# A change to a kernel

A Trainium2 kernel in Tile for eight cores. Each change is traced through the code before it is run; then its result is given, and at the end why.

## The inputs

From the reference program:

~~~python
D_MODEL = 2048
BATCH = 1
SEQ = 1024
DEPTH = 1
D_MIX = D_MODEL
D_HGRN = D_MIX // 2
D_GLA = D_MIX - D_HGRN
HGRN_DK = 128
HGRN_HEADS = D_HGRN // HGRN_DK
HGRN_DV = D_HGRN // HGRN_HEADS
GLA_HEADS = 4
GLA_DK_TOTAL = D_GLA // 2
GLA_DK = GLA_DK_TOTAL // GLA_HEADS
GLA_DV = D_GLA // GLA_HEADS
GLA_GATE_RANK = 16
GLA_GATE_TAU = 16.0
PLE_DIM = 256
CHUNK = 64
EPS = 1e-6
IN_SPLITS = [D_HGRN, D_HGRN, D_HGRN, D_HGRN,
             GLA_DK_TOTAL, GLA_DK_TOTAL, D_GLA, D_GLA,
             GLA_GATE_RANK]
D_IN = sum(IN_SPLITS)
kernel_name = "hgrn2_gla_parallel_heads_ple"
_drawn_inputs = setup_float32
def setup_float32(seed: int = 0) -> dict:
    key = jax.random.key(0)
    ks = jax.random.split(key, 16)
    f32 = jnp.float32
    nrm = lambda k, shape, s: (jax.random.normal(k, shape, f32) * s)
    gain = lambda k, shape: 1.0 + 0.02 * jax.random.normal(k, shape, f32)
    return {
        "x": jax.random.normal(ks[0], (BATCH, SEQ, D_MODEL), f32),
        "p": jax.random.normal(ks[1], (DEPTH, BATCH, SEQ, PLE_DIM), f32),
        "norm_mix_w": gain(ks[2], (DEPTH, D_MODEL)),
        "w_in": nrm(ks[3], (DEPTH, D_MODEL, D_IN), D_MODEL ** -0.5),
        "hgrn_lb": nrm(ks[4], (DEPTH + 1, D_HGRN), 0.1),
        "gla_gate_w2": nrm(ks[5], (DEPTH, GLA_GATE_RANK, GLA_DK_TOTAL), GLA_GATE_RANK ** -0.5),
        "gla_gate_b": nrm(ks[6], (DEPTH, GLA_DK_TOTAL), 0.01),
        "hgrn_norm_w": gain(ks[7], (DEPTH, D_HGRN)),
        "gla_norm_w": gain(ks[8], (DEPTH, D_GLA)),
        "w_out": nrm(ks[9], (DEPTH, D_MIX, D_MODEL), D_MIX ** -0.5),
        "ple_proj": nrm(ks[10], (DEPTH, PLE_DIM, D_MODEL), PLE_DIM ** -0.5),
        "ple_norm_w": gain(ks[11], (DEPTH, D_MODEL)),
        "ple_gate_norm_w": gain(ks[12], (DEPTH, D_MODEL)),
        "ple_gate_w": nrm(ks[13], (DEPTH, D_MODEL, D_MODEL), D_MODEL ** -0.5),
        "ple_gate_b": nrm(ks[14], (DEPTH, D_MODEL), 0.01),
        "final_norm_w": gain(ks[15], (D_MODEL,)),
    }
def setup_float32(seed=0):
    import zlib
    import numpy as np
    out = dict(_drawn_inputs(seed))
    spreads = {}
    factors = {'norm_mix_w': 3.28,
     'hgrn_lb': 8.0,
     'gla_gate_b': 30.002,
     'hgrn_norm_w': 86.989,
     'gla_norm_w': 91.462,
     'ple_norm_w': 200.0,
     'ple_gate_norm_w': 64.0,
     'ple_gate_b': 200.0,
     'final_norm_w': 20.712}
    for name, (base, spread) in spreads.items():
        noise = np.random.default_rng([zlib.crc32(name.encode()), seed]).standard_normal(out[name].shape)
        drawn = base * np.exp(spread * noise) if base else spread * noise
        out[name] = __import__('jax').numpy.asarray(drawn.astype(out[name].dtype))
    for name, factor in factors.items():
        out[name] = (out[name] * factor).astype(out[name].dtype)
    return out
def setup_inputs():
    return {k: jnp.asarray(v).astype(jnp.bfloat16) for k, v in setup_float32(0).items()}
~~~

## The kernel

This version passes the check below.

~~~python
from contextlib import ExitStack
import numpy as np
from concourse import bass, mybir
from concourse.libnrt import PhysicalAddress, get_dma_mask_from_physical, logical_to_physical_core_id
from concourse.kernels.custom_comms.operand import DstId, remote_transfer
BF = mybir.dt.bfloat16
F32 = mybir.dt.float32
U16 = mybir.dt.uint16
ACT = mybir.ActivationFunctionType
OP = mybir.AluOpType
AX = mybir.AxisListType
POOL = mybir.EngineType.Pool
SP = mybir.EngineType.SP
DVE = mybir.EngineType.DVE
PEE = mybir.EngineType.PE
RG = [list(range(8))]
D = 2048
KT = 16
EPS = 1e-6
SCALE = 128.0 ** -0.5
LEVELS = (2, 4, 8, 16, 32, 64)
T = 512
def input_shard_spec():
    return {}
def core_of(arm, r):
    pd = logical_to_physical_core_id(arm.logical - arm.logical % 8 + r, arm.node_id_4, trn_type="TRN2")
    return PhysicalAddress.from_phys(pd), get_dma_mask_from_physical(int(arm) % 128, pd)
def level_masks():
    j = np.arange(128)[:, None]
    i = np.arange(128)[None, :]
    ms = [((j // 2 == i // 2) & (j <= i))]
    for m in (2, 4, 8):
        ms.append((j // (2 * m) == i // (2 * m)) & (j % (2 * m) < m) & (i % (2 * m) >= m))
    return np.stack([m.astype(np.float32) for m in ms], 1)
def halves(t, m):
    v = t.rearrange("p (n two m) -> p n two m", two=2, m=m)
    return v[:, :, 0, :], v[:, :, 1, :]
def kernel(tc, ins, outs):
    nc = tc.nc
    V, S, G, PE = nc.vector, nc.scalar, nc.gpsimd, nc.tensor
    x, out, w_in = ins["x"][0], outs[0][0], ins["w_in"][0]
    pid = nc.partition_id()
    half = pid // 4
    hg = pid % 4
    with (
        tc.sbuf_pool(name="big", bufs=1) as big,
        tc.sbuf_pool(name="one", bufs=1) as one,
        tc.sbuf_pool(name="two", bufs=2) as two,
        tc.psum_pool(name="pacc", bufs=3) as pacc,
        tc.psum_pool(name="ptp", bufs=2) as ptp,
        tc.psum_pool(name="psc", bufs=3) as psc,
        ExitStack() as order,
    ):
        def acc(shape=(128, 512), dt=F32):
            return pacc.tile(list(shape), dt, name="acc", tag="acc")
        def tps(shape, dt=BF):
            return ptp.tile(list(shape), dt, name="tp", tag="tp")
        def scb(shape=(128, 4, 128), dt=F32):
            return psc.tile(list(shape), dt, name="sc", tag="sc")
        WH, WG, GAT = 0, 32768, 32768 + 25088
        wf, wq, wi, wz = [big.tile([128, KT, 256], BF, name=f"wh{i}", offset=WH + 8192 * i) for i in range(4)]
        gv = big.tile([128, KT, 272], BF, name="gv", offset=WG)
        gkw = big.tile([128, KT, 128], BF, name="gkw", offset=WG + 8704)
        gqw = big.tile([128, KT, 128], BF, name="gqw", offset=WG + 12800)
        gz = big.tile([128, KT, 256], BF, name="gz", offset=WG + 16896)
        xt = [big.tile([128, D], BF, name=f"xt{i}", offset=GAT + 4096 * i) for i in range(4)]
        xs = [big.tile([128, D], BF, name=f"xs{i}", offset=GAT + 16384 + 4096 * i) for i in range(2)]
        idf = big.tile([128, 128], F32, name="idf", offset=GAT + 24576)
        mkf = big.tile([128, 512], F32, name="mkf", offset=GAT + 25088)
        po = big.tile([128, 4, 256], BF, name="po", offset=GAT + 27136)
        scr = big.tile([128, 1024], BF, name="scr", offset=GAT + 29184)
        UT = GAT + 32768
        uT = big.tile([128, KT, T], BF, name="uT", offset=UT)
        def wload(dst, col, n):
            nc.sync.dma_start(out=dst, in_=w_in[:, bass.ds(col, n)].rearrange("(k p) c -> p k c", p=128))
        def xload(i):
            nc.sync.dma_start(out=xt[i][:], in_=x[bass.ds(half * 512 + i * 128, 128), :])
        ident_d = nc.inline_tensor(np.eye(128, dtype=np.float32), name="ident_f32")
        masks_d = nc.inline_tensor(level_masks().reshape(128, 512), name="masks_f32")
        warm = one.tile([1, 8], F32, name="warm")
        V.memset(warm[:], 0.0)
        S.activation(out=warm[:], in_=warm[:], func=ACT.Silu)
        xload(0)
        nc.scalar.dma_start(out=idf[:], in_=ident_d[:, :])
        rows = one.tile([16, 2, 128], BF, name="rows")
        w2 = one.tile([16, 128], BF, name="w2")
        def row(i, n, ap):
            nc.sync.dma_start(out=rows[i:i + n, 1, :], in_=ap.rearrange("(a p) -> a p", p=128))
        nc.scalar.dma_start(out=rows[:, 0, :], in_=ins["norm_mix_w"][0].rearrange("(a p) -> a p", p=128))
        wload(gv[:, :, 0:256], hg * 256 + 5120, 256)
        nc.sync.dma_start(out=gv[:, :, 256:272], in_=w_in[:, 7168:7184].rearrange("(k p) c -> p k c", p=128))
        xload(1)
        xload(2)
        xload(3)
        wload(wf[:], hg * 256 + 1024, 256)
        for a in range(2):
            row(4 + 2 * a, 2, ins["hgrn_lb"][a, bass.ds(hg * 256, 256)])
        row(8, 2, ins["hgrn_norm_w"][0, bass.ds(hg * 256, 256)])
        row(10, 2, ins["gla_norm_w"][0, bass.ds(hg * 256, 256)])
        row(12, 1, ins["gla_gate_b"][0, bass.ds(hg * 128, 128)])
        row(0, 4, ins["ple_gate_norm_w"][0, bass.ds(hg * 512, 512)])
        nc.sync.dma_start(out=w2[:], in_=ins["gla_gate_w2"][0, :, bass.ds(hg * 128, 128)])
        wload(wq[:], hg * 256, 256)
        wload(gkw[:], hg * 128 + 4608, 128)
        wload(gqw[:], hg * 128 + 4096, 128)
        nc.sync.dma_start(out=mkf[:], in_=masks_d[:, :])
        wload(wi[:], hg * 256 + 2048, 256)
        wload(wz[:], hg * 256 + 3072, 256)
        wload(gz[:], hg * 256 + 6144, 256)
        nc.sync.dma_start(out=po[:], in_=ins["p"][0, 0, bass.ds(half * 512, 512), :].rearrange("(b p) c -> p b c", p=128))
        plw = one.tile([128, 2, 512], BF, name="plw")
        nc.sync.dma_start(out=plw[:], in_=ins["ple_proj"][0, :, bass.ds(hg * 512, 512)].rearrange("(k p) c -> p k c", p=128))
        pnw = one.tile([128, 512], BF, name="pnw")
        nc.sync.dma_start(out=pnw[:], in_=ins["ple_norm_w"][0:1, bass.ds(hg * 512, 512)].to_broadcast((128, 512)))
        mhalf = one.tile([128, 4], F32, name="mhalf")
        G.memset(mhalf[:], -0.5)
        def rsqrt_into(dst, src):
            G.tensor_tensor(out=dst, in0=src, in1=mhalf[:, 0:src.shape[1]], op=OP.pow)
        ident = one.tile([128, 128], BF, name="ident")
        V.tensor_copy(out=ident[:], in_=idf[:])
        prf = one.tile([128, 32], F32, name="prf")
        def params(i, n):
            prp = tps((128, 16))
            PE.transpose(prp[:, 0:n], rows[0:n, i, :], ident[0:n, 0:n])
            V.tensor_copy(out=prf[:, 16 * i:16 * i + n], in_=prp[:, 0:n])
        params(0, 16)
        nmw, pgw, gb1 = prf[:, 0:16], prf[:, 16:20], prf[:, 28:29]
        vH = one.tile([128, 4, 256], BF, name="vH")
        vG = one.tile([128, 4, 256], BF, name="vG")
        sz = one.tile([128, 4, 512], BF, name="sz")
        st = one.tile([128, 4, 4], F32, name="st")
        def token_proj(i, w, c, n):
            ps = acc((128, n))
            for k in range(KT):
                PE.matmul(ps[:], lhsT=uT[:, k, i * 128:(i + 1) * 128], rhs=w[:, k, c:c + n], start=(k == 0), stop=(k == KT - 1))
            return ps
        def make_u(i):
            s_ = st[:, i, :]
            S.activation(out=scr[:], in_=xt[i][:, 0:1024], func=ACT.Square, accum_out=s_[:, 0:1])
            if i == 0:
                V.scalar_tensor_tensor(out=xs[1][:, 0:1024], in0=xt[i][:, 1024:2048], scalar=1.0, in1=xt[i][:, 1024:2048], op0=OP.mult, op1=OP.mult, accum_out=s_[:, 1:2])
            else:
                S.activation(out=scr[:], in_=xt[i][:, 1024:2048], func=ACT.Square, accum_out=s_[:, 1:2])
            V.tensor_add(out=s_[:, 2:3], in0=s_[:, 0:1], in1=s_[:, 1:2])
            V.tensor_scalar(out=s_[:, 2:3], in0=s_[:, 2:3], scalar1=1.0 / D, scalar2=EPS, op0=OP.mult, op1=OP.add)
            rsqrt_into(s_[:, 3:4], s_[:, 2:3])
            V.tensor_scalar(out=xs[i % 2][:], in0=xt[i][:], scalar1=s_[:, 3:4], scalar2=None, op0=OP.mult)
            for q2 in range(2):
                tp = scb((128, 8, 128), BF)
                for a in range(8):
                    k = q2 * 8 + a
                    PE.transpose(tp[:, a, :], xs[i % 2][:, k * 128:(k + 1) * 128], ident[:])
                V.tensor_tensor(out=uT[:, q2 * 8:q2 * 8 + 8, i * 128:(i + 1) * 128], in0=tp[:], in1=nmw[:, q2 * 8:q2 * 8 + 8, None].to_broadcast((128, 8, 128)), op=OP.mult)
        with tc.manual_schedule(engines={DVE, POOL}):
            for i in range(4):
                make_u(i)
        glr = one.tile([128, 4, 16], BF, name="glr")
        for i in range(4):
            ps = token_proj(i, gv, 0, 272)
            S.copy(out=vG[:, i, :], in_=ps[:, 0:256])
            S.copy(out=glr[:, i, :], in_=ps[:, 256:272])
        params(1, 13)
        dl = one.tile([128, 2], F32, name="dl")
        V.tensor_sub(out=dl[:], in0=prf[:, 20:22], in1=prf[:, 22:24])
        lb = one.tile([128, 2], F32, name="lb")
        S.activation(out=lb[:], in_=dl[:], func=ACT.Tanh, scale=0.5)
        V.tensor_scalar(out=lb[:], in0=lb[:], scalar1=0.5, scalar2=0.5, op0=OP.mult, op1=OP.add)
        c0 = one.tile([128, 2], F32, name="c0")
        V.tensor_scalar(out=c0[:], in0=lb[:], scalar1=0.5, scalar2=0.5, op0=OP.mult, op1=OP.add)
        c1 = one.tile([128, 2], F32, name="c1")
        V.tensor_scalar(out=c1[:], in0=lb[:], scalar1=-0.5, scalar2=0.5, op0=OP.mult, op1=OP.add)
        c1n = one.tile([128, 2], F32, name="c1n")
        V.tensor_scalar(out=c1n[:], in0=lb[:], scalar1=0.5, scalar2=-0.5, op0=OP.mult, op1=OP.add)
        nws = one.tile([128, 4], F32, name="nws")
        V.tensor_scalar(out=nws[:, 0:2], in0=prf[:, 26:28], scalar1=SCALE, scalar2=None, op0=OP.mult)
        V.tensor_scalar(out=nws[:, 2:4], in0=prf[:, 24:26], scalar1=SCALE, scalar2=None, op0=OP.mult)
        mk = one.tile([128, 4, 128], U16, name="mk")
        G.tensor_copy(out=mk[:].rearrange("p a b -> p (a b)"), in_=mkf[:])
        Kz = [[one.tile([128, T], BF, name=f"kz{i}{j}") for j in range(2)] for i in range(2)]
        for a in Kz:
            for b in a:
                G.memset(b[:], 0.0)
        Ab = [one.tile([128, 4, 128], BF, name=f"Ab{i}") for i in range(3)]
        for a in Ab:
            G.memset(a[:], 0.0)
        Qi = [one.tile([128, T], BF, name=f"Qi{i}") for i in range(3)]
        Sl = big.tile([128, 4, 512], F32, name="Sl", offset=WH + 16384)
        Sb = one.tile([128, 3, 512], BF, name="Sb")
        Sf = [one.tile([128, 256], BF, name=f"Sf{i}") for i in range(2)]
        Sin = [one.tile([128, 256], BF, name=f"Sin{i}") for i in range(2)]
        for s_ in Sin:
            G.memset(s_[:], 0.0)
        Pc = one.tile([128, 3, 4], F32, name="Pc")
        OFF = (256, 384, 0)
        DV = (128, 128, 256)
        def t16(name, bufs=2):
            return two.tile([128, T], BF, name=name, tag=name, bufs=bufs)
        def t32(name, bufs=2):
            return two.tile([128, T], F32, name=name, tag=name, bufs=bufs)
        def feat_proj(w, c):
            ps = acc()
            for k in range(KT):
                PE.matmul(ps[:], lhsT=w[:, k, c:c + 128], rhs=uT[:, k, :], start=(k == 0), stop=(k == KT - 1))
            return ps
        def ladder(hd, q, k, F, E, kz):
            kev, kod = Kz[kz]
            R = t32("R", 3)
            r = {}
            f0, f1 = halves(F[:], 1)
            r0, r1 = halves(R[:], 1)
            q0, q1 = halves(q[:], 1)
            k0, k1 = halves(k[:], 1)
            Q1 = t16("Q1")
            a0, a1 = halves(Q1[:], 1)
            G.memset(r1, 1.0)
            G.tensor_copy(out=halves(kev[:], 1)[0], in_=k0)
            G.tensor_copy(out=halves(kod[:], 1)[1], in_=k1)
            S.copy(out=a0, in_=q0)
            S.copy(out=r0, in_=f1)
            E.tensor_tensor(op=OP.mult, out=a1, in0=q1, in1=f1)
            E.tensor_tensor(op=OP.mult, out=f1, in0=f1, in1=f0)
            for m in LEVELS:
                X = t16(f"X{m}")
                x0, x1 = halves(X[:], m)
                f0, f1 = halves(F[:], m)
                r0, r1 = halves(R[:], m)
                q0, q1 = halves(q[:], m)
                k0, k1 = halves(k[:], m)
                n = T // (2 * m)
                E.tensor_tensor(op=OP.mult, out=x0, in0=k0, in1=r0)
                E.tensor_tensor(op=OP.mult, out=x1, in0=q1, in1=f1)
                E.tensor_tensor(op=OP.mult, out=r0, in0=r0, in1=f1[:, :, m - 1:m].to_broadcast((128, n, m)))
                E.tensor_tensor(op=OP.mult, out=f1, in0=f1, in1=f0[:, :, m - 1:m].to_broadcast((128, n, m)))
                r[m] = X
            Ks = t16("Ks")
            E.tensor_tensor(op=OP.mult, out=Ks[:], in0=k[:], in1=R[:])
            E.tensor_tensor(op=OP.mult, out=Qi[hd][:], in0=q[:], in1=F[:])
            E.tensor_copy(out=Pc[:, hd, 0:3], in_=F[:].rearrange("p (c t) -> p c t", t=128)[:, 0:3, 127])
            r.update(kev=kev, kod=kod, Q1=Q1, q=q, Ks=Ks, F=F)
            return r
        def state_gen(hd, r):
            dv = DV[hd]
            v = (vH[:, :, 0:128], vH[:, :, 128:256], vG[:])[hd]
            o = OFF[hd]
            kp = tps((128, 4, 128))
            for c in range(4):
                PE.transpose(kp[:, c, :], r["Ks"][:, c * 128:(c + 1) * 128], ident[:])
            kT = two.tile([128, 4, 128], BF, name="kT", tag="kT")
            S.copy(out=kT[:], in_=kp[:])
            yield
            yield
            for c2 in range(0, 4, 512 // dv):
                sp = scb((128, 512 // dv, dv))
                for c in range(c2, c2 + 512 // dv):
                    PE.matmul(sp[:, c - c2, :], lhsT=kT[:, c, :], rhs=v[:, c, :], start=True, stop=True)
                for c in range(c2, c2 + 512 // dv):
                    if c == 0:
                        V.tensor_copy(out=Sl[:, 0, o:o + dv], in_=sp[:, 0, :])
                    else:
                        V.scalar_tensor_tensor(out=Sl[:, c, o:o + dv], in0=Sl[:, c - 1, o:o + dv], scalar=r["F"][:, c * 128 + 127:c * 128 + 128], in1=sp[:, c - c2, :], op0=OP.mult, op1=OP.add)
                yield
            S.copy(out=Sf[0][:, o - 256:o - 256 + dv] if hd < 2 else Sf[1][:], in_=Sl[:, 3, o:o + dv])
            for c in (1, 2):
                V.tensor_mul(out=Pc[:, hd, c:c + 1], in0=Pc[:, hd, c:c + 1], in1=Pc[:, hd, c - 1:c])
        def carry(hd):
            o, dv = OFF[hd], DV[hd]
            si = Sin[1][:] if hd == 2 else Sin[0][:, o - 256:o - 256 + dv]
            for c in range(3):
                V.scalar_tensor_tensor(out=Sb[:, c, o:o + dv], in0=si, scalar=Pc[:, hd, c:c + 1], in1=Sl[:, c, o:o + dv], op0=OP.mult, op1=OP.add)
        def score_gen(hd, r):
            A = Ab[hd]
            ch = [slice(c * 128, (c + 1) * 128) for c in range(4)]
            for i, m in enumerate((1, 2, 4, 8)):
                ps = scb()
                for c in range(4):
                    if m == 1:
                        PE.matmul(ps[:, c, :], lhsT=r["kev"][:, ch[c]], rhs=r["Q1"][:, ch[c]], start=True, stop=False)
                        PE.matmul(ps[:, c, :], lhsT=r["kod"][:, ch[c]], rhs=r["q"][:, ch[c]], start=False, stop=True)
                    else:
                        PE.matmul(ps[:, c, :], lhsT=r[m][:, ch[c]], rhs=r[m][:, ch[c]], start=True, stop=True)
                V.copy_predicated(out=A[:], mask=mk[:, i:i + 1, :].to_broadcast((128, 4, 128)), data=ps[:])
                yield
            for m in (16, 32, 64):
                ps = scb()
                for c in range(4):
                    PE.matmul(ps[:, c, :], lhsT=r[m][:, ch[c]], rhs=r[m][:, ch[c]], start=True, stop=True)
                for b in range(0, 128, 2 * m):
                    S.copy(out=A[b:b + m, :, b + m:b + 2 * m], in_=ps[b:b + m, :, b + m:b + 2 * m])
                yield
        def feat_gen(w, c, done):
            ps = acc()
            for k in range(KT):
                PE.matmul(ps[:], lhsT=w[:, k, c:c + 128], rhs=uT[:, k, :], start=(k == 0), stop=(k == KT - 1))
                yield
            done(ps)
        def token_gen(i, w, n, done):
            ps = acc((128, n))
            for k in range(KT):
                PE.matmul(ps[:], lhsT=uT[:, k, i * 128:(i + 1) * 128], rhs=w[:, k, 0:n], start=(k == 0), stop=(k == KT - 1))
                yield
            done(ps)
        def weave(main, side=(), every=4):
            side = iter(side)
            for n, _ in enumerate(main):
                if n % every == every - 1:
                    next(side, None)
            for _ in side:
                pass
        def part(main, side, every):
            for n, _ in enumerate(main):
                if n % every == every - 1:
                    next(side, None)
        order.enter_context(tc.manual_schedule(engines={PEE}))
        glrT = one.tile([16, T], BF, name="glrT")
        gF = t32("F", 3)
        def gate_gen():
            glrT_p = tps((16, T))
            for i in range(4):
                PE.transpose(glrT_p[:, i * 128:(i + 1) * 128], glr[:, i, :], ident[:])
            S.copy(out=glrT[:], in_=glrT_p[:])
            yield
            yield
            lg = acc()
            PE.matmul(lg[:], lhsT=w2[:], rhs=glrT[:], start=True, stop=True)
            ab, mx, mn = [big.tile([128, T], F32, name=f"gt{i}", offset=GAT + 2048 * i) for i in range(3)]
            gb1n = one.tile([128, 1], F32, name="gb1n")
            V.tensor_scalar(out=gb1n[:], in0=gb1, scalar1=-1.0, scalar2=None, op0=OP.mult)
            S.activation(out=ab[:], in_=lg[:], func=ACT.Abs, bias=gb1)
            S.activation(out=mx[:], in_=lg[:], func=ACT.Relu, scale=-1.0, bias=gb1n[:])
            S.activation(out=ab[:], in_=ab[:], func=ACT.Exp, scale=-1.0)
            S.activation(out=ab[:], in_=ab[:], func=ACT.Ln, bias=1.0)
            G.tensor_tensor(out=mn[:], in0=mx[:], in1=ab[:], op=OP.add)
            S.activation(out=gF[:], in_=mn[:], func=ACT.Exp, scale=-1.0 / 16.0)
            yield
        pT = one.tile([128, 2, 512], BF, name="pT")
        def pt_gen():
            pT_p = scb((128, 2, 512), BF)
            for a in range(2):
                for b in range(4):
                    PE.transpose(pT_p[:, a, b * 128:(b + 1) * 128], po[:, b, a * 128:(a + 1) * 128], ident[:])
                yield
            S.copy(out=pT[:], in_=pT_p[:])
        Fh = [t32("F", 3) for _ in range(2)]
        kk = [t16("k", 3) for _ in range(3)]
        qq = [t16("q", 3) for _ in range(3)]
        def put_f(hd):
            def done(ps):
                th = t32("R", 3)
                S.activation(out=th[:], in_=ps[:], func=ACT.Tanh, scale=0.5)
                S.activation(out=Fh[hd][:], in_=th[:], func=ACT.Identity, scale=c1[:, hd:hd + 1], bias=c0[:, hd:hd + 1])
                S.activation(out=kk[hd][:], in_=th[:], func=ACT.Identity, scale=c1n[:, hd:hd + 1], bias=c1[:, hd:hd + 1])
            return done
        def put(dst, func=ACT.Copy):
            return lambda ps: S.activation(out=dst, in_=ps[:], func=func)
        weave(feat_gen(wf, 0, put_f(0)), gate_gen(), 4)
        weave(feat_gen(wq, 0, put(qq[0][:], ACT.Silu)))
        lad = {0: ladder(0, qq[0], kk[0], Fh[0], V, 0)}
        weave(feat_gen(gkw, 0, put(kk[2][:])))
        weave(feat_gen(gqw, 0, put(qq[2][:])))
        lad[2] = ladder(2, qq[2], kk[2], gF, G, 1)
        weave(feat_gen(wf, 128, put_f(1)), pt_gen(), 8)
        sg = score_gen(0, lad[0])
        part(feat_gen(wq, 128, put(qq[1][:], ACT.Silu)), sg, 4)
        for i in range(4):
            part(token_gen(i, wi, 256, put(vH[:, i, :])), sg, 4)
        lad[1] = ladder(1, qq[1], kk[1], Fh[1], V, 0)
        Yb = [one.tile([128, 4, 512], BF, name=f"Yb{b}") for b in range(4)]
        Hb = [one.tile([128, 4, 516], U16, name=f"Hb{b}") for b in range(4)]
        Fs = [one.tile([128, 4, 2], U16, name=f"Fs{b}") for b in range(4)]
        gat = [big.tile([128, 8, 512], BF, name=f"gat{b}", offset=GAT + 8192 * b) for b in range(4)]
        with tc.collective(replica_groups=RG, shared_outs=[t[:] for t in (*Sin, *Yb, *Hb, *Fs, *gat)], sems=18) as cc:
            def send_state(i):
                for arm in tc.SwitchCoreId([POOL], n=512):
                    me = arm.logical % 8
                    if me < 4:
                        pa, m = core_of(arm, me + 4)
                        cc.remote_dma(Sin[i][:], Sf[i][:], remote_sem=cc.sems[i], pid=pa.pnc, routing_id=pa.rid, dma_engine_mask=m)
                    else:
                        cc.wait_entry_barrier(synchronizes=[])
                        cc.wait_inc(cc.sems[i], 8, acquire=[Sin[i][:]])
            def share(sem, src, dst):
                for arm in tc.SwitchCoreId([POOL], n=512):
                    me = arm.logical % 8
                    tr = []
                    for d in range(4):
                        pa, m = core_of(arm, me - me % 4 + d)
                        assert m == 0xFFFF
                        tr.append(remote_transfer(dst_ids=[DstId(rid=pa.rid, pnc=pa.pnc)], dma_engine_mask=0xF << (4 * d),
                                                  remote_sem=cc.sems[sem].sem, src=src[:], dst=dst[:, me % 4, :]))
                    cc.remote_dma_fused(tr)
                cc.wait_inc(cc.sems[sem], 16, acquire=[dst[:]])
            wo = big.tile([128, KT, 512], BF, name="wo", offset=WH)
            nc.sync.dma_start(out=wo[:], in_=ins["w_out"][0, :, bass.ds(hg * 512, 512)].rearrange("(k p) c -> p k c", p=128))
            wg_at, wz_at, ut_at = [WG], [WG + 16896], [UT]
            def late(at, shape, dt, name):
                n = int(np.prod(shape[1:])) * (4 if dt == F32 else 2)
                t = big.tile(list(shape), dt, name=name, offset=at[0])
                at[0] += (n + 31) // 32 * 32
                return t
            rot = {}
            def spin(name, dt=BF, n=512, at=None, bufs=2):
                if name not in rot:
                    rot[name] = [0, [late(at or wg_at, (128, n), dt, f"{name}{i}") for i in range(bufs)]]
                r_ = rot[name]
                r_[0] += 1
                return r_[1][r_[0] % len(r_[1])]
            xq = late(wg_at, (128, 4, 512), BF, "xq")
            nc.sync.dma_start(out=xq[:], in_=x[bass.ds(half * 512, 512), bass.ds(hg * 512, 512)].rearrange("(b p) c -> p b c", p=128))
            er = late(wg_at, (128, 4, 512), BF, "er")
            def z_gen(i, w, o):
                return token_gen(i, w, 256, put(sz[:, i, o:o + 256], ACT.Silu))
            weave(z_gen(0, wz, 256), state_gen(0, lad[0]), 4)
            weave(z_gen(0, gz, 0))
            weave(z_gen(1, wz, 256), state_gen(1, lad[1]), 5)
            send_state(0)
            weave(z_gen(1, gz, 0), state_gen(2, lad[2]), 4)
            send_state(1)
            sg = score_gen(1, lad[1])
            part(z_gen(2, wz, 256), sg, 3)
            for _ in sg:
                pass
            for hd in range(2):
                carry(hd)
            weave(score_gen(2, lad[2]))
            carry(2)
            def readout(b):
                o = scb((128, 512))
                bs = slice(b * 128, (b + 1) * 128)
                for n, hd in enumerate((2, 0, 1)):
                    os_ = slice(OFF[hd], OFF[hd] + DV[hd])
                    v = (vH[:, b, 0:128], vH[:, b, 128:256], vG[:, b, :])[hd]
                    if b == 0:
                        s_prev = Sin[1][:] if hd == 2 else Sin[0][:, OFF[hd] - 256:OFF[hd] - 256 + DV[hd]]
                    else:
                        s_prev = Sb[:, b - 1, os_]
                    PE.matmul(o[:, os_], lhsT=Ab[hd][:, b, :], rhs=v, start=(n == 0), stop=False, skip_group_check=True)
                    PE.matmul(o[:, os_], lhsT=Qi[hd][:, bs], rhs=s_prev, start=False, stop=True, skip_group_check=True)
                ss = two.tile([128, 4], F32, name="ss", tag="ss")
                sq = spin("sq")
                for hd in range(3):
                    os_ = slice(OFF[hd], OFF[hd] + DV[hd])
                    S.activation(out=sq[:, os_], in_=o[:, os_], func=ACT.Square, scale=SCALE / DV[hd] ** 0.5, accum_out=ss[:, hd:hd + 1])
                V.tensor_scalar(out=ss[:, 0:3], in0=ss[:, 0:3], scalar1=EPS, scalar2=None, op0=OP.add)
                rs = two.tile([128, 4], F32, name="rs", tag="rs")
                rsqrt_into(rs[:, 0:3], ss[:, 0:3])
                y = spin("y", bufs=4)
                for hd in range(3):
                    os_ = slice(OFF[hd], OFF[hd] + DV[hd])
                    V.scalar_tensor_tensor(out=y[:, os_], in0=o[:, os_], scalar=rs[:, hd:hd + 1], in1=sz[:, b, os_], op0=OP.mult, op1=OP.mult)
                return y
            def send_y(b, y):
                tp = tps((128, 4, 128))
                for j in range(4):
                    PE.transpose(tp[:, j, :], y[:, j * 128:(j + 1) * 128], ident[:])
                ym = spin("ym")
                V.tensor_tensor(out=ym[:].rearrange("p (j t) -> p j t", j=4), in0=tp[:], in1=nws[:, :, None].to_broadcast((128, 4, 128)), op=OP.mult)
                share(2 + b, ym, Yb[b])
            ys = [readout(0)]
            weave(z_gen(2, gz, 0))
            ys.append(readout(1))
            weave(z_gen(3, wz, 256))
            ys.append(readout(2))
            weave(z_gen(3, gz, 0))
            gw = big.tile([128, KT, 512], BF, name="gw", offset=WH + 16384)
            nc.sync.dma_start(out=gw[:], in_=ins["ple_gate_w"][0, :, bass.ds(hg * 512, 512)].rearrange("(k p) c -> p k c", p=128))
            gbb = late(ut_at, (128, 512), BF, "gbb")
            nc.sync.dma_start(out=gbb[:], in_=ins["ple_gate_b"][0:1, bass.ds(hg * 512, 512)].to_broadcast((128, 512)))
            fnw = late(ut_at, (128, 512), BF, "fnw")
            nc.sync.dma_start(out=fnw[:], in_=ins["final_norm_w"][bass.ds(hg * 512, 512)].rearrange("(a d) -> a d", a=1).to_broadcast((128, 512)))
            Hm = [late(ut_at, (128, 516), U16, f"Hm{b}") for b in range(4)]
            def e_batch(b):
                ps = acc()
                for a in range(2):
                    PE.matmul(ps[:], lhsT=pT[:, a, b * 128:(b + 1) * 128], rhs=plw[:, a, :], start=(a == 0), stop=(a == 1))
                sq = spin("sq")
                S.activation(out=sq[:], in_=ps[:], func=ACT.Square, accum_out=Hm[b][:, 514:516].bitcast(F32))
                V.tensor_mul(out=er[:, b, :], in0=ps[:], in1=pnw[:])
            send_y(0, ys[0])
            e_batch(0)
            ys.append(readout(3))
            e_batch(1)
            send_y(1, ys[1])
            e_batch(2)
            send_y(2, ys[2])
            e_batch(3)
            send_y(3, ys[3])
            hf = [late(ut_at, (128, 512), F32, f"hf{b}") for b in range(4)]
            def w_out(b):
                ps = acc()
                for s in range(4):
                    for j in range(4):
                        k = 8 + 2 * s + j if j < 2 else 2 * s + j - 2
                        PE.matmul(ps[:], lhsT=Yb[b][:, s, j * 128:(j + 1) * 128], rhs=wo[:, k, :], start=(s + j == 0), stop=(s + j == 6))
                V.tensor_add(out=hf[b][:], in0=ps[:], in1=xq[:, b, :])
            def share_h(b):
                hb = spin("hb", at=ut_at, bufs=1)
                V.tensor_copy(out=hb[:], in_=hf[b][:])
                sq = spin("sq")
                S.activation(out=sq[:], in_=hf[b][:], func=ACT.Square, accum_out=Hm[b][:, 512:514].bitcast(F32))
                tp = tps((128, 4, 128))
                for j in range(4):
                    PE.transpose(tp[:, j, :], hb[:, j * 128:(j + 1) * 128], ident[:])
                V.tensor_tensor(out=Hm[b][:, 0:512].bitcast(BF).rearrange("p (j t) -> p j t", j=4), in0=tp[:], in1=pgw[:, :, None].to_broadcast((128, 4, 128)), op=OP.mult)
                share(6 + b, Hm[b], Hb[b])
            def gate(b):
                sm = two.tile([128, 4], F32, name="sm", tag="sm")
                sums = Hb[b][:].rearrange("p s f -> p (s f)").bitcast(F32).rearrange("p (s f) -> p f s", s=4)[:, 256:258, :]
                V.reduce_sum(out=sm[:, 0:2], in_=sums, axis=AX.X)
                V.tensor_scalar(out=sm[:, 0:2], in0=sm[:, 0:2], scalar1=1.0 / D, scalar2=EPS, op0=OP.mult, op1=OP.add)
                rsqrt_into(sm[:, 2:4], sm[:, 0:2])
                e2 = spin("e2", at=wz_at)
                V.tensor_scalar(out=e2[:], in0=er[:, b, :], scalar1=sm[:, 3:4], scalar2=0.5, op0=OP.mult, op1=OP.mult)
                ps = acc()
                for s in range(4):
                    for j in range(4):
                        PE.matmul(ps[:], lhsT=Hb[b][:, s, j * 128:(j + 1) * 128].bitcast(BF), rhs=gw[:, 4 * s + j, :], start=(s + j == 0), stop=(s + j == 6))
                return sm, e2, ps
            def gate_out(b, sm, e2, ps):
                lgt = spin("lgt", F32, at=wz_at)
                V.scalar_tensor_tensor(out=lgt[:], in0=ps[:], scalar=sm[:, 2:3], in1=gbb[:], op0=OP.mult, op1=OP.add)
                S.activation(out=lgt[:], in_=lgt[:], func=ACT.Tanh, scale=0.5)
                V.scalar_tensor_tensor(out=lgt[:], in0=lgt[:], scalar=1.0, in1=e2[:], op0=OP.add, op1=OP.mult)
                V.tensor_add(out=hf[b][:], in0=hf[b][:], in1=lgt[:])
                fm = two.tile([128, 2], U16, name="fm", tag="fm")
                sq = spin("sq")
                S.activation(out=sq[:], in_=hf[b][:], func=ACT.Square, accum_out=fm[:].bitcast(F32))
                share(10 + b, fm, Fs[b])
            def finish(b):
                fs = two.tile([128, 2], F32, name="fs", tag="fs")
                V.reduce_sum(out=fs[:, 0:1], in_=Fs[b][:].rearrange("p s f -> p (s f)").bitcast(F32), axis=AX.X)
                V.tensor_scalar(out=fs[:, 0:1], in0=fs[:, 0:1], scalar1=1.0 / D, scalar2=EPS, op0=OP.mult, op1=OP.add)
                rsqrt_into(fs[:, 1:2], fs[:, 0:1])
                om = spin("om", at=wz_at)
                V.scalar_tensor_tensor(out=om[:], in0=hf[b][:], scalar=fs[:, 1:2], in1=fnw[:], op0=OP.mult, op1=OP.mult)
                for arm in tc.SwitchCoreId([POOL, SP], n=512):
                    me = arm.logical % 8
                    pa, m = core_of(arm, 0)
                    cc.remote_dma(gat[b][:, me, :], om[:], remote_sem=cc.sems[14 + b], pid=pa.pnc, routing_id=pa.rid, dma_engine_mask=m)
                    if me == 0:
                        cc.wait_inc(cc.sems[14 + b], 4 * 16 + 4 * 8, acquire=[gat[b][:]])
                        for q in range(2):
                            nc.sync.dma_start(out=out[512 * q + 128 * b:512 * q + 128 * b + 128, :].rearrange("p (r f) -> p r f", f=512), in_=gat[b][:, 4 * q:4 * q + 4, :])
            w_out(0)
            w_out(1)
            share_h(0)
            w_out(2)
            share_h(1)
            w_out(3)
            share_h(2)
            g = gate(0)
            share_h(3)
            for b in range(4):
                gate_out(b, *g)
                if b < 3:
                    g = gate(b + 1)
                finish(b)
~~~

## The check

Each version is built for the chip and then run in the instruction-level simulator with its race detector on. The run must end, and the outputs must be finite and agree with the reference within bounds. A version can fail by a data race, a semaphore race, a deadlock, NaN or inf, wrong values, a read of memory that it has not written, or a refusal by the build. The simulator fills memory that was never written with NaN and refuses most reads of bytes that still belong to an earlier tile. Tile gives a tile its slot at its first write; tiles of one tag take their slots in the order in which the code first writes them, while other ready work may be reordered; a deadlock over slots is found when the kernel is built.

## Change 1, to the kernel above

~~~diff
--- before.py
+++ after.py
@@ -57,7 +57,7 @@
             return ptp.tile(list(shape), dt, name="tp", tag="tp")
         def scb(shape=(128, 4, 128), dt=F32):
             return psc.tile(list(shape), dt, name="sc", tag="sc")
-        WH, WG, GAT = 0, 32768, 32768 + 25088
+        WH, WG, GAT = 0, 32768 + 128, 32768 + 25088 + 128
         wf, wq, wi, wz = [big.tile([128, KT, 256], BF, name=f"wh{i}", offset=WH + 8192 * i) for i in range(4)]
         gv = big.tile([128, KT, 272], BF, name="gv", offset=WG)
         gkw = big.tile([128, KT, 128], BF, name="gkw", offset=WG + 8704)
@@ -69,7 +69,7 @@
         mkf = big.tile([128, 512], F32, name="mkf", offset=GAT + 25088)
         po = big.tile([128, 4, 256], BF, name="po", offset=GAT + 27136)
         scr = big.tile([128, 1024], BF, name="scr", offset=GAT + 29184)
-        UT = GAT + 32768
+        UT = GAT + 32768 + 128
         uT = big.tile([128, KT, T], BF, name="uT", offset=UT)
         def wload(dst, col, n):
             nc.sync.dma_start(out=dst, in_=w_in[:, bass.ds(col, n)].rearrange("(k p) c -> p k c", p=128))
@@ -112,6 +112,7 @@
         nc.sync.dma_start(out=plw[:], in_=ins["ple_proj"][0, :, bass.ds(hg * 512, 512)].rearrange("(k p) c -> p k c", p=128))
         pnw = one.tile([128, 512], BF, name="pnw")
         nc.sync.dma_start(out=pnw[:], in_=ins["ple_norm_w"][0:1, bass.ds(hg * 512, 512)].to_broadcast((128, 512)))
+        G.tensor_scalar(out=pnw[:], in0=pnw[:], scalar1=0.5, scalar2=None, op0=OP.mult)
         mhalf = one.tile([128, 4], F32, name="mhalf")
         G.memset(mhalf[:], -0.5)
         def rsqrt_into(dst, src):
@@ -154,6 +155,8 @@
         with tc.manual_schedule(engines={DVE, POOL}):
             for i in range(4):
                 make_u(i)
+        gw = big.tile([128, KT, 512], BF, name="gw", offset=GAT)
+        nc.sync.dma_start(out=gw[:], in_=ins["ple_gate_w"][0, :, bass.ds(hg * 512, 512)].rearrange("(k p) c -> p k c", p=128))
         glr = one.tile([128, 4, 16], BF, name="glr")
         for i in range(4):
             ps = token_proj(i, gv, 0, 272)
@@ -212,9 +215,14 @@
             k0, k1 = halves(k[:], 1)
             Q1 = t16("Q1")
             a0, a1 = halves(Q1[:], 1)
-            G.memset(r1, 1.0)
-            G.tensor_copy(out=halves(kev[:], 1)[0], in_=k0)
-            G.tensor_copy(out=halves(kod[:], 1)[1], in_=k1)
+            if hd == 1:
+                V.memset(r1, 1.0)
+                S.copy(out=halves(kev[:], 1)[0], in_=k0)
+                S.copy(out=halves(kod[:], 1)[1], in_=k1)
+            else:
+                G.memset(r1, 1.0)
+                G.tensor_copy(out=halves(kev[:], 1)[0], in_=k0)
+                G.tensor_copy(out=halves(kod[:], 1)[1], in_=k1)
             S.copy(out=a0, in_=q0)
             S.copy(out=r0, in_=f1)
             E.tensor_tensor(op=OP.mult, out=a1, in0=q1, in1=f1)
@@ -322,7 +330,7 @@
             yield
             lg = acc()
             PE.matmul(lg[:], lhsT=w2[:], rhs=glrT[:], start=True, stop=True)
-            ab, mx, mn = [big.tile([128, T], F32, name=f"gt{i}", offset=GAT + 2048 * i) for i in range(3)]
+            ab, mx, mn = [big.tile([128, T], F32, name=f"gt{i}", offset=GAT + 16384 + 2048 * i) for i in range(3)]
             gb1n = one.tile([128, 1], F32, name="gb1n")
             V.tensor_scalar(out=gb1n[:], in0=gb1, scalar1=-1.0, scalar2=None, op0=OP.mult)
             S.activation(out=ab[:], in_=lg[:], func=ACT.Abs, bias=gb1)
@@ -366,9 +374,8 @@
         lad[1] = ladder(1, qq[1], kk[1], Fh[1], V, 0)
         Yb = [one.tile([128, 4, 512], BF, name=f"Yb{b}") for b in range(4)]
         Hb = [one.tile([128, 4, 516], U16, name=f"Hb{b}") for b in range(4)]
-        Fs = [one.tile([128, 4, 2], U16, name=f"Fs{b}") for b in range(4)]
-        gat = [big.tile([128, 8, 512], BF, name=f"gat{b}", offset=GAT + 8192 * b) for b in range(4)]
-        with tc.collective(replica_groups=RG, shared_outs=[t[:] for t in (*Sin, *Yb, *Hb, *Fs, *gat)], sems=18) as cc:
+        gat = [big.tile([128, 8, 516], U16, name=f"gat{b}", offset=(WH, GAT)[b // 2] + 16384 + 8256 * (b % 2)) for b in range(4)]
+        with tc.collective(replica_groups=RG, shared_outs=[t[:] for t in (*Sin, *Yb, *Hb, *gat)], sems=14) as cc:
             def send_state(i):
                 for arm in tc.SwitchCoreId([POOL], n=512):
                     me = arm.logical % 8
@@ -411,18 +418,23 @@
                 return token_gen(i, w, 256, put(sz[:, i, o:o + 256], ACT.Silu))
             weave(z_gen(0, wz, 256), state_gen(0, lad[0]), 4)
             weave(z_gen(0, gz, 0))
-            weave(z_gen(1, wz, 256), state_gen(1, lad[1]), 5)
-            send_state(0)
+            weave(z_gen(1, wz, 256))
             weave(z_gen(1, gz, 0), state_gen(2, lad[2]), 4)
             send_state(1)
+            weave(z_gen(2, wz, 256), state_gen(1, lad[1]), 4)
+            send_state(0)
             sg = score_gen(1, lad[1])
-            part(z_gen(2, wz, 256), sg, 3)
-            for _ in sg:
+            part(z_gen(2, gz, 0), sg, 3)
+            sg2 = score_gen(2, lad[2])
+            zg = z_gen(3, wz, 256)
+            for g_ in (sg, sg2):
+                for _ in g_:
+                    for _ in range(3):
+                        next(zg, None)
+            for _ in zg:
                 pass
-            for hd in range(2):
+            for hd in (2, 0, 1):
                 carry(hd)
-            weave(score_gen(2, lad[2]))
-            carry(2)
             def readout(b):
                 o = scb((128, 512))
                 bs = slice(b * 128, (b + 1) * 128)
@@ -454,15 +466,12 @@
                     PE.transpose(tp[:, j, :], y[:, j * 128:(j + 1) * 128], ident[:])
                 ym = spin("ym")
                 V.tensor_tensor(out=ym[:].rearrange("p (j t) -> p j t", j=4), in0=tp[:], in1=nws[:, :, None].to_broadcast((128, 4, 128)), op=OP.mult)
-                share(2 + b, ym, Yb[b])
-            ys = [readout(0)]
-            weave(z_gen(2, gz, 0))
-            ys.append(readout(1))
-            weave(z_gen(3, wz, 256))
-            ys.append(readout(2))
+                yms[b] = ym
+            def share_y(b):
+                share(2 + b, yms[b], Yb[b])
+            yms = {}
+            ys = [readout(0), readout(1)]
             weave(z_gen(3, gz, 0))
-            gw = big.tile([128, KT, 512], BF, name="gw", offset=WH + 16384)
-            nc.sync.dma_start(out=gw[:], in_=ins["ple_gate_w"][0, :, bass.ds(hg * 512, 512)].rearrange("(k p) c -> p k c", p=128))
             gbb = late(ut_at, (128, 512), BF, "gbb")
             nc.sync.dma_start(out=gbb[:], in_=ins["ple_gate_b"][0:1, bass.ds(hg * 512, 512)].to_broadcast((128, 512)))
             fnw = late(ut_at, (128, 512), BF, "fnw")
@@ -474,16 +483,21 @@
                     PE.matmul(ps[:], lhsT=pT[:, a, b * 128:(b + 1) * 128], rhs=plw[:, a, :], start=(a == 0), stop=(a == 1))
                 sq = spin("sq")
                 S.activation(out=sq[:], in_=ps[:], func=ACT.Square, accum_out=Hm[b][:, 514:516].bitcast(F32))
-                V.tensor_mul(out=er[:, b, :], in0=ps[:], in1=pnw[:])
+                S.copy(out=er[:, b, :], in_=ps[:])
+            ys.append(readout(2))
             send_y(0, ys[0])
             e_batch(0)
             ys.append(readout(3))
+            share_y(0)
+            send_y(1, ys[1])
+            share_y(1)
             e_batch(1)
-            send_y(1, ys[1])
             e_batch(2)
             send_y(2, ys[2])
+            share_y(2)
             e_batch(3)
             send_y(3, ys[3])
+            share_y(3)
             hf = [late(ut_at, (128, 512), F32, f"hf{b}") for b in range(4)]
             def w_out(b):
                 ps = acc()
@@ -509,7 +523,7 @@
                 V.tensor_scalar(out=sm[:, 0:2], in0=sm[:, 0:2], scalar1=1.0 / D, scalar2=EPS, op0=OP.mult, op1=OP.add)
                 rsqrt_into(sm[:, 2:4], sm[:, 0:2])
                 e2 = spin("e2", at=wz_at)
-                V.tensor_scalar(out=e2[:], in0=er[:, b, :], scalar1=sm[:, 3:4], scalar2=0.5, op0=OP.mult, op1=OP.mult)
+                V.scalar_tensor_tensor(out=e2[:], in0=er[:, b, :], scalar=sm[:, 3:4], in1=pnw[:], op0=OP.mult, op1=OP.mult)
                 ps = acc()
                 for s in range(4):
                     for j in range(4):
@@ -521,25 +535,26 @@
                 S.activation(out=lgt[:], in_=lgt[:], func=ACT.Tanh, scale=0.5)
                 V.scalar_tensor_tensor(out=lgt[:], in0=lgt[:], scalar=1.0, in1=e2[:], op0=OP.add, op1=OP.mult)
                 V.tensor_add(out=hf[b][:], in0=hf[b][:], in1=lgt[:])
-                fm = two.tile([128, 2], U16, name="fm", tag="fm")
                 sq = spin("sq")
-                S.activation(out=sq[:], in_=hf[b][:], func=ACT.Square, accum_out=fm[:].bitcast(F32))
-                share(10 + b, fm, Fs[b])
-            def finish(b):
-                fs = two.tile([128, 2], F32, name="fs", tag="fs")
-                V.reduce_sum(out=fs[:, 0:1], in_=Fs[b][:].rearrange("p s f -> p (s f)").bitcast(F32), axis=AX.X)
-                V.tensor_scalar(out=fs[:, 0:1], in0=fs[:, 0:1], scalar1=1.0 / D, scalar2=EPS, op0=OP.mult, op1=OP.add)
-                rsqrt_into(fs[:, 1:2], fs[:, 0:1])
-                om = spin("om", at=wz_at)
-                V.scalar_tensor_tensor(out=om[:], in0=hf[b][:], scalar=fs[:, 1:2], in1=fnw[:], op0=OP.mult, op1=OP.mult)
-                for arm in tc.SwitchCoreId([POOL, SP], n=512):
+                om = spin("om", U16, 516, at=wz_at)
+                S.activation(out=sq[:], in_=hf[b][:], func=ACT.Square, accum_out=om[:, 512:514].bitcast(F32))
+                V.tensor_mul(out=om[:, 0:512].bitcast(BF), in0=hf[b][:], in1=fnw[:])
+                for arm in tc.SwitchCoreId([POOL], n=512):
                     me = arm.logical % 8
                     pa, m = core_of(arm, 0)
-                    cc.remote_dma(gat[b][:, me, :], om[:], remote_sem=cc.sems[14 + b], pid=pa.pnc, routing_id=pa.rid, dma_engine_mask=m)
-                    if me == 0:
-                        cc.wait_inc(cc.sems[14 + b], 4 * 16 + 4 * 8, acquire=[gat[b][:]])
+                    cc.remote_dma(gat[b][:, me, 0:514], om[:, 0:514], remote_sem=cc.sems[10 + b], pid=pa.pnc, routing_id=pa.rid, dma_engine_mask=m)
+            def finish(b):
+                for arm in tc.SwitchCoreId([POOL, SP, DVE], n=512):
+                    if arm.logical % 8 == 0:
+                        cc.wait_inc(cc.sems[10 + b], 4 * 16 + 4 * 8, acquire=[gat[b][:]])
+                        fs = two.tile([128, 4], F32, name="fs", tag="fs")
+                        V.reduce_sum(out=fs[:, 0:2], in_=gat[b][:].rearrange("p r f -> p (r f)").bitcast(F32).rearrange("p (q s f) -> p q f s", q=2, s=4)[:, :, 256, :], axis=AX.X)
+                        V.tensor_scalar(out=fs[:, 0:2], in0=fs[:, 0:2], scalar1=1.0 / D, scalar2=EPS, op0=OP.mult, op1=OP.add)
+                        rsqrt_into(fs[:, 2:4], fs[:, 0:2])
                         for q in range(2):
-                            nc.sync.dma_start(out=out[512 * q + 128 * b:512 * q + 128 * b + 128, :].rearrange("p (r f) -> p r f", f=512), in_=gat[b][:, 4 * q:4 * q + 4, :])
+                            g4 = gat[b][:, 4 * q:4 * q + 4, 0:512].bitcast(BF)
+                            V.tensor_scalar(out=g4, in0=g4, scalar1=fs[:, 2 + q:3 + q], scalar2=None, op0=OP.mult)
+                            nc.sync.dma_start(out=out[512 * q + 128 * b:512 * q + 128 * b + 128, :].rearrange("p (r f) -> p r f", f=512), in_=g4)
             w_out(0)
             w_out(1)
             share_h(0)
@@ -553,4 +568,6 @@
                 gate_out(b, *g)
                 if b < 3:
                     g = gate(b + 1)
-                finish(b)
+                if b > 0:
+                    finish(b - 1)
+            finish(3)
~~~

### Trace

1. Hunks in order.
   - `WG` and `GAT` move up 128 bytes; `UT` moves up 256 in all.
   - `pnw` is halved in place on Pool.
   - `gw` moves from `WH + 16384` to `GAT` and is loaded after `make_u`.
   - Ladder 1's memset and copies leave Pool.
   - The `gt` tiles move to `GAT + 16384`.
   - `Fs` goes; `gat` becomes U16 of 516 columns at `(WH, GAT)[b // 2] + 16384 + 8256 * (b % 2)`; sems fall from 18 to 14.
   - State, score, z and carry are reordered; `share_y` is split off.
   - `er` becomes a plain copy, and `pnw` enters at `e2`.
   - `om` carries a sum in columns 512:514, and core 0 does the final scaling.

2. Byte map. WG = 32896, GAT = 57984, UT = 90880. `wi` is 16384..24576, `wz` is 24576..32768, `Sl` is 4·512·4 = 8192 bytes at 16384..24576. A `gat` tile is 8·516·2 = 8256 bytes: gat0 16384..24640, gat1 24640..32896 (ends at WG), gat2 74368..82624, gat3 82624..90880 (ends at UT). So the 128-byte shifts fit exactly. gat0 lies over `wi`, `Sl` and the start of `wz`; gat1 lies over `wz`.

3. `gw` covers 57984..74368, exactly the four `xt` tiles, whose last readers are in `make_u`. `gt` covers 74368..80512, inside the dead `xs` tiles. Those moves trace cleanly, and neither touches gat0 or gat1.

4. `pnw`: the load writes it, Pool halves it (SBUF, exact in bf16), and `gate` reads it. The product er·rstd·(pnw/2) is the old one. `S.copy(out=er[:, b, :], in_=ps[:])` is a ScalarE read of PSUM, which is legal. Ladder 1's V and S operands are all in SBUF. Values stand.

5. The y path: `yms = {}` runs before the first `send_y`. `readout(0)` needs `sz` rows 0, written by the two z_gen(0) calls; `readout(1)` needs z_gen(1), done; `readout(2)` needs z_gen(2, wz) and z_gen(2, gz), both before it; `readout(3)` follows z_gen(3, gz). In the loop, `sg` has 2 yields left of 7 and `sg2` has 7, so 9·3 = 27 pulls cover 16 trips; `zg` is drained after. Semaphores: 0, 1, 2..5, 6..9, 10..13, hence 14 fits, and the 96 awaited on 10+b is the old figure.

6. Final reduction: 8·516 U16 is 8·258 F32; split q=2, s=4, f=258, index 256 is columns 512:514, which `gat[b][:, me, 0:514]` delivers. Columns 514:516 are never written, and no compute reads them. `fs[:, 2 + q:3 + q]` picks each half's factor. Core 0 scales columns 0:512 in place, then stores.

7. Does the larger `om` fit? `wz_at` starts at WG + 16896, and the gap to GAT is 25088 − 16896 = 8192. `e2` takes 2·1024 = 2048, `lgt` 2·2048 = 4096, `om` 2·1056 = 2112, sum 8256. om1 spans 7200..8232, so it reaches 40 bytes into `gw`. `spin` increments before indexing, so gate_out(0) takes om1 first, while gate(1..3) still read `gw[:, 4 * s + j, :]`.

8. Does that overlap close a cycle? om1's first write must follow the release of `gw`, after gate(3)'s matmuls. Their acc slot (bufs=3) is gate(0)'s, freed by the `lgt` write of gate_out(0), which precedes the `om` write. They need `Hb[3]`, from `share_h(3)` earlier on Pool. By dependencies alone this is only a long delay; the tile code that decides placement is not shown.

9. Back to gat0. Who occupies 16384..24576 while the collective is open? `with tc.collective(replica_groups=RG, shared_outs=[... *gat])` opens before the weave with `state_gen(0, lad[0])`, which makes the first write, `V.tensor_copy(out=Sl[:, 0, o:o + dv], ...)`. The last reads are `in1=Sl[:, c, o:o + dv]` in `carry`. `wz` is read until z_gen(3, wz). In the passing code the gat range held `xt`, `xs`, `idf`, `mkf`, `po`, `scr` and `gt`, whose uses all precede the collective.

10. First case: gat0 is claimed at entry as a tile open to remote writes. Then `Sl`, first written later, must await its release, which follows `finish(0)`. But `finish(0)` depends on `gate_out`, `w_out`, `readout`, `Sb` and thus `Sl`: a cycle visible at the build.

11. Second case: readiness waits for the earlier occupants, with `Sl` ahead of gat0. Cores 4 to 7 run `cc.wait_entry_barrier(synchronizes=[])` and then `cc.wait_inc(cc.sems[i], 8, acquire=[Sin[i][:]])`. Their `carry` reads `si`, so it needs Sin from cores 0 to 3; those sends need the ready signals of cores 4 to 7, which need `Sl` released, which needs `carry`. Again a cycle. For gat1 alone there is none, because z_gen(3, wz) does not read Sin; readiness would only be late.

12. Third case: readiness ignores the occupants. Does data order a write from core 4 into core 0's gat0 after core 0's `carry`? Core 4 obtains from core 0 only `Sf`, copied from `Sl[:, 3]` before `carry`; its Yb and Hb come from cores 4 to 7. No line passes core 0's `carry` or last `wz` read to core 4 except the barrier. That would be an unordered remote write, hence a race. How the collective treats `shared_outs` is not printed, and the Trainium skill does not say.

13. Could per-buffer readiness rescue it? That would need a separate signal for gat0 emitted after `carry`, awaited only by the last transfers. The printed code shows one `tc.collective` and one entry barrier, waited for at the first send; nothing printed shows a second.

14. Weighing. Steps 3 to 6 close. The finding is gat0 over `Sl` (and gat0 and gat1 over `wz`), tiles live inside the collective that offers gat to its peers. Claim at entry and readiness after release both give a cycle; ignoring occupancy gives a race, ranked second. The om1 overlap adds pressure in the same direction. The likely outcome is a deadlock, probably found when the kernel is built. The doubt left is that the collective's handling of shared outputs is unseen.

Verdict before the run: it deadlocks (chance of passing: 24 in 100).

### Result

The version deadlocked.

~~~text
concourse.bass_interp.DeadlockException: Deadlock detected!
Tile gat0_830 (needed by I-835, InstRemoteDMABroadcastHostgenTriggerAnt from kernel.py::378) is waiting for a slot of tag 'offset=16384 bytes=8256 bufs=1 align_bytes=32' of pool 'big' (bufs=1); live tiles on the bytes of that tag's free slots: wh3_122.
Tile gat1_831 (needed by I-835, InstRemoteDMABroadcastHostgenTriggerAnt from kernel.py::378) is waiting for a slot of tag 'offset=24640 bytes=8256 bufs=1 align_bytes=32' of pool 'big' (bufs=1); live tiles on the bytes of that tag's free slots: wh3_122.
Tile gbb_2731 (needed by I-2732, InstDMACopy from kernel.py::476) is waiting for a slot of tag 'offset=90880 bytes=1024 bufs=1 align_bytes=32' of pool 'big' (bufs=1); live tiles on the bytes of that tag's free slots: uT_137.
Tile sc_1742 (needed by I-1743, InstMatmult from kernel.py::263) is waiting for a slot of tag 'sc' (without tag= or offset=, a tile's tag is its name) of pool 'psc' (bufs=3); all of that tag's slots are held by sc_862, sc_935, sc_944.
If the tiles on a line above must be live at the same time, raise bufs= for their tag or give some of them another tag.
If tiles on the same bytes must be live at the same time, give one of them other bytes, for example with offset= or a larger ring window.
Core 0, ins I-867, InstTensorCopy from kernel.py::266 deadlocked waiting for instruction I-835, InstRemoteDMABroadcastHostgenTriggerAnt from kernel.py::378 to start in instruction I-867
Core 0, ins I-868, InstTensorScalarPtr from kernel.py::268 deadlocked waiting for instruction I-867, InstTensorCopy from kernel.py::266 to complete in instruction I-868
Core 0, ins I-869, InstTensorScalarPtr from kernel.py::268 deadlocked waiting for instruction I-868, InstTensorScalarPtr from kernel.py::268 to complete in instruction I-869
Core 0, ins I-869, InstTensorScalarPtr from kernel.py::268 deadlocked waiting for instruction I-867, InstTensorCopy from kernel.py::266 to start in instruction I-869
[cut]
~~~

## Trying a fix

Steps 9 and 10 found it. I-835, at the collective's opening line, needs `gat0` and `gat1`; `wh3_122` (`wz`) holds bytes of both. I-867, the first write of `Sl`, waits for I-835. Both `gat` tiles need bytes already dead there. Step 7's `om` overrun is mended too.

~~~diff
--- before.py
+++ after.py
@@ -59,5 +59,5 @@
             return psc.tile(list(shape), dt, name="sc", tag="sc")
         WH, WG, GAT = 0, 32768 + 128, 32768 + 25088 + 128
-        wf, wq, wi, wz = [big.tile([128, KT, 256], BF, name=f"wh{i}", offset=WH + 8192 * i) for i in range(4)]
+        wf, wq, wi, wz = [big.tile([128, KT, 256], BF, name=f"wh{i}", offset=WH + 8192 * i + 128 * (i // 2)) for i in range(4)]
         gv = big.tile([128, KT, 272], BF, name="gv", offset=WG)
         gkw = big.tile([128, KT, 128], BF, name="gkw", offset=WG + 8704)
@@ -188,5 +188,5 @@
             G.memset(a[:], 0.0)
         Qi = [one.tile([128, T], BF, name=f"Qi{i}") for i in range(3)]
-        Sl = big.tile([128, 4, 512], F32, name="Sl", offset=WH + 16384)
+        Sl = big.tile([128, 4, 512], F32, name="Sl", offset=WH + 16512)
         Sb = one.tile([128, 3, 512], BF, name="Sb")
         Sf = [one.tile([128, 256], BF, name=f"Sf{i}") for i in range(2)]
@@ -375,5 +375,5 @@
         Yb = [one.tile([128, 4, 512], BF, name=f"Yb{b}") for b in range(4)]
         Hb = [one.tile([128, 4, 516], U16, name=f"Hb{b}") for b in range(4)]
-        gat = [big.tile([128, 8, 516], U16, name=f"gat{b}", offset=(WH, GAT)[b // 2] + 16384 + 8256 * (b % 2)) for b in range(4)]
+        gat = [big.tile([128, 8, 516], U16, name=f"gat{b}", offset=(WH, GAT + 16384)[b // 2] + 8256 * (b % 2)) for b in range(4)]
         with tc.collective(replica_groups=RG, shared_outs=[t[:] for t in (*Sin, *Yb, *Hb, *gat)], sems=14) as cc:
             def send_state(i):
@@ -397,7 +397,5 @@
                     cc.remote_dma_fused(tr)
                 cc.wait_inc(cc.sems[sem], 16, acquire=[dst[:]])
-            wo = big.tile([128, KT, 512], BF, name="wo", offset=WH)
-            nc.sync.dma_start(out=wo[:], in_=ins["w_out"][0, :, bass.ds(hg * 512, 512)].rearrange("(k p) c -> p k c", p=128))
-            wg_at, wz_at, ut_at = [WG], [WG + 16896], [UT]
+            wg_at, wz_at, ut_at = [WG], [WG + 16832], [UT]
             def late(at, shape, dt, name):
                 n = int(np.prod(shape[1:])) * (4 if dt == F32 else 2)
@@ -473,4 +471,6 @@
             ys = [readout(0), readout(1)]
             weave(z_gen(3, gz, 0))
+            wo = big.tile([128, KT, 512], BF, name="wo", offset=WH + 16512)
+            nc.sync.dma_start(out=wo[:], in_=ins["w_out"][0, :, bass.ds(hg * 512, 512)].rearrange("(k p) c -> p k c", p=128))
             gbb = late(ut_at, (128, 512), BF, "gbb")
             nc.sync.dma_start(out=gbb[:], in_=ins["ple_gate_b"][0:1, bass.ds(hg * 512, 512)].to_broadcast((128, 512)))
~~~

`gat0` and `gat1` take 0..16512 over `wf` and `wq`, both dead before the collective. `wi`, then `Sl`, take 16512..24704, and `wz` ends at 32896, which is `WG`. `wo` covers both, loaded after `carry` and the last `wz` read. Starting `wz_at` 64 bytes lower ends `om` at `GAT`; the other `late` tiles end at `WG + 16384`. The risk is another fault in the reordered sends or the core 0 arm, hidden by the deadlock. Chance of passing: 80 in 100.

The patched version passed the check.

The run confirms that `gat0` and `gat1` on bytes dead before the collective end the deadlock; it was not made on a chip. The early `gw` load stays. The `w_out` load gives up its overlap with state and scores. "Steps 9 and 10 found it" is half right: step 9 named the tiles, but the reported wait is for I-835 to start, and step 10's wait for the "release" of `gat0` would only come after it. The patch takes both `Sl` and `wz` off the bytes of `gat0` and `gat1`, so no run separates the two overlaps. "The other `late` tiles end at `WG + 16384`" holds for those on `wg_at`. No run tested the `wz_at` shift alone.

## Why change 1 failed

The opening broadcast needs the slots of all its shared buffers, and tiles placed by offset on the same bytes keep the order of their first writes. So the broadcast waits for the last `wz` read, and `Sl`, first written later in the code, waits for the broadcast.

What joins the two in the reported deadlock is the order on PE. While `Sl` waits, the `scb` tiles that feed it never drain: `state_gen(0, ...)` takes one and `state_gen(2, ...)` two, which are all three `psc` slots. The next sum matmul, that of `state_gen(1, ...)`, has none. `manual_schedule(engines={PEE})` fixes the PE order, and that matmul stands before the matmuls of `z_gen(3, wz, 256)`. So `wz` never dies.

The overlap of `gat0` and `Sl` would be enough without `wz`. `Sl`, first written later, must wait for the last use of `gat0`, which is in `finish(0)`, and `finish(0)` depends on `Sl` through `Sb` and `readout`. The build stopped before that wait.

Before the change all four `gat` tiles lay in the `GAT` region, whose earlier tiles were finished with before the collective.

On a chip. The build stops while the instructions are being ordered, so no program exists and nothing reaches a chip.

The trace in hindsight. Right outcome, partly by another mechanism. Step 9 decided it: `wz` and `Sl` are used inside the collective that offers `gat`.

Step 10's "must await its release, which follows `finish(0)`" follows from the order of first writes, but it is not the reported cycle: `gat0` never got its slot, and I-867 waits for I-835 "to start". Step 11 put "`Sl` ahead of gat0"; the message has `Sl` behind. No step followed the three `psc` slots and the fixed PE order back to `wz`.

Step 12's case, where readiness ignores the occupants, is ruled out: the broadcast does wait for them. Steps 10 to 13 rested on collective code that is not printed. Step 7's 40-byte overlap of `om1` and `gw` recounts correctly. The patched version lacks it, but no run shows whether it would have failed the check.

To carry over. When a collective's shared output is moved onto other bytes, list every tile on those bytes that is still read or first written inside the collective, and check two things. The last read of an earlier tile must not stand behind work that needs the entry broadcast, whether through data, slots or a fixed engine order. The last use of the shared output must not depend on a tile first written later on its bytes.
